# A change to a kernel

A Trainium2 kernel in raw Bass. Each change is traced through the code before it is run; then its result is given, and at the end why.

## The inputs

From the reference program:

~~~python
D_MODEL = 1024
BATCH = 1
SEQ = 1024
DEPTH = 2
DEC_BATCH = 8
DEC_SEQ = 4
PAST_LEN = 1024
PAGE_SIZE = 128
MIX_WIDTH = D_MODEL
M_HEADS = 4
M_DV = (MIX_WIDTH // 2) // M_HEADS
M_DK = M_DV // 2
M_WIDTH = M_HEADS * M_DV
M_CHUNK = 64
GATE_CAP = 15.0
A_HEADS = 4
A_NOPE = 128
A_ROPE = 64
A_DV = (MIX_WIDTH - M_WIDTH) // A_HEADS
A_WIDTH = A_HEADS * A_DV
Q_RANK = 384
KV_RANK = 256
LAT_DIM = KV_RANK + A_ROPE
ROPE_THETA = 10000.0
Q_BLOCK = 128
D_FF = 2816
CONV_W = 3
PLE_DIM = 256
EPS = 1e-6
IN_SIZES = (M_HEADS * M_DK, M_HEADS * M_DK, M_WIDTH, M_WIDTH, M_HEADS, M_HEADS, Q_RANK, KV_RANK, A_ROPE)
kernel_name = 'hymba_mlstm_mla_convffn_step'
~~~

The reference program's inputs, by name, type and shape:

~~~text
x_prompt: float32 [1, 1024, 1024]
x_sample: float32 [8, 4, 1024]
p_prompt: float32 [2, 1, 1024, 256]
p_sample: float32 [2, 8, 4, 256]
cache_mla: float32 [2, 80, 128, 320]
state_mlstm_C: float32 [2, 8, 4, 64, 128]
state_mlstm_n: float32 [2, 8, 4, 64]
state_mlstm_m: float32 [2, 8, 4]
state_ffn_conv: float32 [2, 8, 2, 5632]
page_table: int32 [8, 8]
norm_mix: float32 [2, 1024]
w_in: float32 [2, 1024, 2248]
m_gate_bias: float32 [2, 2, 4]
m_norm: float32 [2, 4, 128]
mla_q_norm: float32 [2, 384]
mla_w_uq: float32 [2, 384, 768]
mla_kv_norm: float32 [2, 256]
mla_w_uk: float32 [2, 256, 4, 128]
mla_w_uv: float32 [2, 256, 4, 128]
w_out: float32 [2, 1024, 1024]
norm_ffn: float32 [2, 1024]
ffn_w_up: float32 [2, 1024, 5632]
ffn_conv: float32 [2, 3, 5632]
ffn_conv_b: float32 [2, 5632]
ffn_w_down: float32 [2, 2816, 1024]
ple_norm: float32 [2, 1024]
ple_w_gate: float32 [2, 1024, 1024]
ple_w_proj: float32 [2, 256, 1024]
final_norm: float32 [1024]
~~~

## The kernel

This version passes the check below. Parts that the changes do not touch are left out, as marked.

~~~python
import contextlib
import math
from contextlib import ExitStack
import numpy as np
import concourse.bass as bass
from concourse import mybir
F32 = mybir.dt.float32
F32R = mybir.dt.float32r
I32 = mybir.dt.int32
ALU = mybir.AluOpType
ACT = mybir.ActivationFunctionType
AXX = mybir.AxisListType.X
P = 128
D_MODEL, SEQ, DEPTH = 1024, 1024, 2
DEC_BATCH, DEC_SEQ, PAGE, N_PAGES = 8, 4, 128, 8
M_HEADS, M_DK, M_DV = 4, 64, 128
A_HEADS, A_NOPE, A_ROPE, A_DV = 4, 128, 64, 128
Q_RANK, KV_RANK = 384, 256
# ... lines 19 to 21 left out
NS = DEC_BATCH * DEC_SEQ
NT = SEQ + NS
# ... lines 24 to 29 left out
SCALE = (A_NOPE + A_ROPE) ** -0.5
NEG = -1.0e30
ROW = N_PAGES * P
RW = PAGE * A_ROPE // P
KW, VW = KV_RANK + RW, KV_RANK
MW = KW + VW
PW = N_PAGES * MW
C_ID, C_PERM, C_ONE, C_ST, C_QK, C_SEL = 0, P, 2 * P, 3 * P, 4 * P, 5 * P
C_MS = C_SEL + 4 * P
C_NEW = C_MS + NS
# ... lines 40 to 48 left out
M_CKV = 0
# ... lines 50 to 53 left out
M_QK = M_QR + 2 * NT
M_KN = M_QK + 2 * NT + TT * 256
M_VT = M_KN + A_HEADS * SEQ
M_CQ = M_VT + SEQ // P * A_HEADS * A_DV
# ... lines 58 to 62 left out
M_CQH = M_SSQ + 4 * TT + 4
# ... lines 64 to 67 left out
X_AT = SLAB - KX * NT
M_PAGES = M_CQ + 4 * SEQ + 8
class Slab:
    def __init__(self, nc, stack):
        self.nc = nc
        stack.enter_context(nc.sbuf_tensor("slab", [P, SLAB], F32))
        self.base = nc.sbuf_base - 4 * SLAB
    def at(self, word, name, shape, dt=F32):
        assert word % 8 == 0 and word + math.prod(shape[1:]) <= SLAB, name
        return self.nc.alloc_sbuf_tensor_at(name, shape, dt, offset=self.base + 4 * word)
    def bump(self, word, end=SLAB):
        def take(name, shape, dt=F32):
            nonlocal word
            got = self.at(word, name, shape, dt)
            word += (math.prod(shape[1:]) + 7) // 8 * 8
            assert word <= end, name
            return got
        return take
# ... lines 86 to 106 left out
def phase(nc, **names):
    ph = Phase(nc, names)
    with nc.Block() as block:
        yield ph, block
    ph.close()
class Chain:
    def __init__(self, eng, sem, base=0):
        self.eng, self.sem, self.base, self.n = eng, sem, base, 0
    def __call__(self, instruction):
        self.n += 1
        instruction.then_inc(self.sem, 1)
        self.eng.wait_ge(self.sem, self.base + self.n)
RING = dict(stage_loaded=2, hi_made=1, lo_made=1)
class WeightRing:
    def __init__(self, take, ph, name, slots=2, stages=None, width=JW, take_parts=None):
        self.ph = ph
        self.stages = slots if stages is None else stages
        self.stage = take(f"{name}_weight_stage", [P, self.stages, width], F32)
        take = take if take_parts is None else take_parts
        self.parts = take(f"{name}_weight_parts", [P, slots, 2, width], F32R)
    def load(self, sp, j, src, width, slot=None, half=None, free=None):
# ... lines 128 to 135 left out
        half = j // self.stages if half is None else half
# ... lines 137 to 163 left out
        self.w_ukv = op["w_ukv"]
        self.w_ukT = op["w_ukT"]
# ... lines 166 to 181 left out
def ds1(i):
    return bass.ds(i, 1)
# ... lines 184 to 187 left out
    at = c * P if c < TT - 1 else NT - P
    return slice(at, at + P)
class Norm:
    def __init__(self, take, ph, core, name, source, scaled_to, gain, out=None):
        self.ph, self.core, self.source, self.scaled_to = ph, core, source, scaled_to
# ... lines 193 to 232 left out
        self.ph, self.core = ph, core
# ... lines 234 to 248 left out
def first_squares(nc, core):
    with ExitStack() as st:
        take = core.slab.bump(0)
        X = take("x_first", [P, KX, NT])
        ph, block = st.enter_context(phase(nc, **SQUARES, x_loaded=KX, x_stored=KX))
        squares = Squares(take, ph, core, "first")
        @block.sync
        def _(sp):
            for k in range(KX):
                sp.dma_start(X[:, k, :], core.x_in[:, k, :]).then_inc(ph["x_loaded"][k], 16)
            for k in range(KX):
                sp.wait_ge(ph["x_loaded"][k], 16)
                sp.dma_start(core.x_dram[:, k, :], X[:, k, :]).then_inc(ph["x_stored"][k], 16)
            for k in range(KX):
                sp.wait_ge(ph["x_stored"][k], 16)
        @block.scalar
        def _(act):
            for g in range(KX * NC):
                if g % NC == 0:
                    act.wait_ge(ph["x_loaded"][g // NC], 16)
                squares.square(act, X, g)
        @block.vector
        def _(dve):
            for g in range(KX * NC):
                squares.add(dve, g)
def final_norm(nc, core, gain):
    with ExitStack() as st:
        take = core.slab.bump(0)
        X = take("x_last", [P, KX, NT])
        ph, block = st.enter_context(phase(nc, **NORM, x_loaded=KX, y_stored=KX))
        norm = Norm(take, ph, core, "final_norm", lambda k: X[:, k, :], lambda k: X[:, k, :], gain)
        @block.sync
        def _(sp):
            for k in range(KX):
                sp.dma_start(X[:, k, :], core.x_dram[:, k, :]).then_inc(ph["x_loaded"][k], 16)
            for k in range(KX):
                sp.wait_ge(ph["hf_made"], k + 1)
                sp.dma_start(core.y_out[:, k, :], X[:, k, :]).then_inc(ph["y_stored"][k], 16)
            for k in range(KX):
                sp.wait_ge(ph["y_stored"][k], 16)
        @block.tensor
        def _(pe):
            norm.sums(pe)
            norm.spread(pe)
        @block.scalar
        def _(act):
            norm.root(act)
            norm.keep(act)
        @block.vector
        def _(dve):
            norm.inverse(dve)
            dve.wait_ge(ph["spread_made"], 3)
            for k in range(KX):
                dve.wait_ge(ph["x_loaded"][k], 16)
                norm.scale(dve, k)
def first_job(pe, ph, ps, W, H, split, groups=2 * NC):
# ... lines 305 to 313 left out
def part(h):
    return slice(64 * (h % 2), 64 * (h % 2) + 64)
# ... lines 316 to 319 left out
    groups, starts = [], []
# ... lines 321 to 326 left out
def mix_projection(nc, core, mem):
    l = core.l
    ckv, kr, cq, qT, kTM, vTM = mem.ckv, mem.kr, mem.cq, mem.qT, mem.kTM, mem.vTM
# ... lines 330 to 336 left out
    B_D, B_A, B_S, B_KT, B_UPD, B_NUM = 3, 4, 5, 7, 7, 3
    with ExitStack() as st:
        slab = core.slab
        H = Halves(slab.at(M_CATM, "h_high", [P, KX, NT], F32R), slab.at(M_CQH, "h_low", [P, KX, NT], F32R))
        sb = slab.bump(M_CQH + KX * NT)
# ... lines 342 to 346 left out
        def view(at, n, pattern=None, rows_=P, **sizes):
# ... lines 348 to 363 left out
        ph, block = st.enter_context(phase(
            nc, **RING, **NORM, mm_done=1, bank_free=1, og_stored=2, ones_made=1, x_loaded=XS,
            gates_loaded=1, gate_act=1, gate_dve=1, gate_tr=1, gate_zeroed=1, m_ready=1, m_stored=1, cwc_made=1,
            state_zeroed=1, bcast_done=1, kT_done=1, s_done=1, num_done=1, upd_done=1, kT_made=1,
            dm_made=1, decay_made=1, qa_made=1, sd_made=1, kw_made=1, den_step=1, h_made=1,
            state_made=1, sq_step=1, state_stored=1))
# ... lines 370 to 372 left out
        ps = core.psum
# ... lines 374 to 418 left out
        def _(pool):
            pool.memset(vTM[:, :, :, M_DV:M_DV + 1], 1.0).then_inc(ph["ones_made"], 1)
            pool.memset(mp[:, :], 0.0).then_inc(ph["gate_zeroed"], 1)
            pool.memset(hS[:], 0.0).then_inc(ph["state_zeroed"], 1)
            pool.memset(ssq[:], 1.0).then_inc(ph["state_zeroed"], 1)
            pool.wait_ge(ph["nlo_made"], KX)
            pool.memset(cwr, 0.0).then_inc(ph["gate_zeroed"], 1)
            pool.wait_ge(ph["gate_tr"], 2)
            pool.wait_ge(ph["gate_act"], 6)
            pool.memset(state, 0.0).then_inc(ph["state_zeroed"], 1)
# ... lines 429 to 728 left out
def mla_prepare(nc, core, mem):
    l = core.l
    at = core.slab.at
    C = SEQ // P
    ckv, kr, cq, qT, kTM, vTM = mem.ckv, mem.kr, mem.cq, mem.qT, mem.kTM, mem.vTM
    rows, cwc, hS, ssq = mem.rows, mem.cwc, mem.hS, mem.ssq
    catm, qn, qr, kn, vt = mem.cat, mem.qn, mem.qr, mem.kn, mem.vt
# ... lines 736 to 747 left out
    take = core.slab.bump(M_KN + 4 * NT)
# ... lines 749 to 764 left out
    B_ROW, B_S, B_SUM, B_OUT = 3, 4, 6, 6
    B_A, KT_ = 7, 8 * NS
# ... lines 767 to 769 left out
    ps = core.psum
    with ExitStack() as st:
        ph, block = st.enter_context(phase(
            nc, **RING, cs_loaded=1, og_loaded=1, c0_loaded=1, ukv_loaded=1, ukv_hi=1, ukv_lo=1,
            sq_made=1, sqq_step=1, sqk_step=1, sums_done=1, rt_made=1, rs_made=1, rb_done=1, scaled=1,
            ahi_made=1, alo_made=1, mm_done=1, bank_free=1, vt_made=1, rot_done=1, rope_step=1, roped=1,
            lat_stored=1, hrt_made=1, hrs_made=1, hn_made=1, otr_done=1, og_made=1, cat_made=1,
            kT_done=1, kT_made=1, s_done=1, step=1, decay_made=1, num_done=1, kwb_made=1, upd_done=1,
# ... lines 778 to 839 left out
        def _(pe):
# ... lines 841 to 920 left out
            def heads_turned(c):
# ... lines 922 to 926 left out
                for h in range(M_HEADS):
                    tr = pe.transpose(ps[:, B_OUT + c % 2, h * P:(h + 1) * P], heads_of(c)[:, h, :], core.ident)
# ... lines 929 to 974 left out
        def _(dve):
            step = Chain(dve, ph["step"])
            sqk_step = Chain(dve, ph["sqk_step"])
            def scale(i):
                src, gain, which, _, _ = tiles[i]
# ... lines 980 to 987 left out
            def low(i):
                src, _, _, hi, lo = tiles[i]
# ... lines 990 to 1009 left out
            def turned(n, bank, dst, c):
                dve.wait_ge(ph["rot_done"], n + 1)
                dve.tensor_tensor(dst[:, chunk(c)], ps[:, bank, 0:CH], cs[:, 1, chunk(c)], ALU.mult)\
                   .then_inc(ph["rope_step"], 1)
# ... lines 1014 to 1089 left out
        def _(act):
            def evacuate(n):
                act.wait_ge(ph["mm_done"], n + 1)
                if n < UQ:
                    t, c = n // NC, n % NC
                    dst = qr[:, t, chunk(c)] if t < 2 else qn[:, t - 2, chunk(c)]
                    act.activation(dst, ps[:, n % NB, 0:CH], ACT.Copy).then_inc(ph["bank_free"], 1)
# ... lines 1097 to 1100 left out
            def high(i):
                src, _, _, hi, _ = tiles[i]
                act.wait_ge(ph["scaled"], i + 1)
                act.activation(hi, src, ACT.Copy).then_inc(ph["ahi_made"], 1)
# ... lines 1105 to 1107 left out
            act.activation(kT[:], ps[:, B_SUM, KT_:KT_ + 2 * NS].rearrange("p (h n) -> p h n", h=2),
                           ACT.Copy).then_inc(ph["kT_made"], 1)
            act.activation(sqc[:], cq[:, 2, :], ACT.Square).then_inc(ph["sq_made"], 1)
            act.wait_ge(ph["step"], 2)
# ... lines 1112 to 1117 left out
            for i, d in enumerate((Q_RANK, KV_RANK)):
                act.activation(rt[:, 0, i, :], ps[:, B_SUM, 16 * i:16 * i + TT], ACT.Sqrt, bias=core.eps,
                               scale=1.0 / d).then_inc(ph["rt_made"], 1)
# ... lines 1121 to 1124 left out
            for n in range(UQ):
# ... lines 1126 to 1132 left out
                if n == 5:
                    ring.hi(act, 2, W, (ph["mm_done"], 6))
                    act.wait_ge(ph["step"], 14)
                    for h in range(M_HEADS):
                        if h:
                            act.wait_ge(ph["sq_step"], h)
                        act.activation(junk[:], hS[0:NS, h, :], ACT.Square,
                                       accum_out=ssq[0:NS, 4 * C + h:4 * C + h + 1]).then_inc(ph["sq_step"], 1)
                    act.wait_ge(ph["sq_step"], M_HEADS)
                    act.activation(hrt[:, 0, 4 * C:4 * TT], ssq[:, 4 * C:4 * TT], ACT.Sqrt, bias=core.eps,
                                   scale=1.0 / M_DV).then_inc(ph["hrt_made"], 1)
            act.wait_ge(ph["ukv_loaded"], 16)
            act.wait_ge(ph["otr_done"], C)
            act.activation(ukvp[:, 0, :], ukv[:], ACT.Copy).then_inc(ph["ukv_hi"], 1)
            act.wait_ge(ph["cat_made"], TT)
            for e in range(KN):
                evacuate(UQ + e)
def load_pages(sp, core, b, dst, loaded, keys=True, values=True):
    ids = [sp.value_load(core.page_ids[0:1, b * N_PAGES + j:b * N_PAGES + j + 1], min_val=0,
                         max_val=core.n_pool - 1) for j in range(N_PAGES)]
    lo, hi = 0 if keys else KW, MW if values else KW
# ... lines 1154 to 1178 stand in the diff
                h, i = blocks[n]
                if n >= 2:
                    pe.wait_ge(ph["exp_done"], n - 1)
                keys = (i + 1) * P
                for c in range(0, keys, 512):
                    w = min(512, keys - c)
                    out = ps[:, 2 * (n % 2) + c // 512, 0:w]
                    pe.matmul(out, qn[:, h, i * P:(i + 1) * P], kn[:, h, c:c + w], start=True, stop=False)
                    mm = pe.matmul(out, qr[part(h), h // 2, i * P:(i + 1) * P], kr[part(h), c:c + w],
                                   start=False, stop=True)
                mm.then_inc(ph["s_done"], 1)
# ... lines 1190 to 1216 stand in the diff
            def transposed(n):
                if n >= 2:
                    act.wait_ge(ph["o_done"], n - 1)
# ... lines 1220 to 1227 stand in the diff
                    act.wait_ge(ph["tr_done"], first_group[n - 1])
                    act.wait_ge(ph["p_made"], n - 1)
                b = n % 2
                act.activation(pr[:, b, 0:(i + 1) * P],
                               ps[:, 2 * b:2 * b + 2, :].rearrange("p b n -> p (b n)")[:, 0:(i + 1) * P],
                               ACT.Exp, bias=mx[:, b, 1:2], scale=SCALE, accum_out=mx[:, b, 2:3])\
# ... lines 1234 to 1242 stand in the diff
                s = ps[:, 2 * b:2 * b + 2, :].rearrange("p b n -> p (b n)")
                dve.wait_ge(ph["s_done"], n + 1)
                dve.tensor_tensor(s[:, i * P:(i + 1) * P], s[:, i * P:(i + 1) * P],
                                  core.const[:, C_QK:C_QK + P], ALU.add).then_inc(ph["masked"], 1)
                dve.wait_ge(ph["masked"], n + 1)
                if n >= 2:
                    dve.wait_ge(ph["rec_step"], n - 1)
                dve.reduce_max(mx[:, b, 0:1], s[:, 0:(i + 1) * P], AXX).then_inc(ph["max_step"], 1)
                dve.wait_ge(ph["max_step"], n + 1)
                dve.tensor_scalar(mx[:, b, 1:2], mx[:, b, 0:1], -SCALE, None, ALU.mult)\
                   .then_inc(ph["neg_made"], 1)
# ... lines 1254 to 1261 stand in the diff
                dve.wait_ge(ph["exp_done"], n + 1)
                dve.reciprocal(mx[:, b, 3:4], mx[:, b, 2:3]).then_inc(ph["rec_step"], 1)
# ... lines 1264 to 1443 stand in the diff
    with ExitStack() as st:
        ph, block = st.enter_context(phase(nc, **RING, **SQUARES, x_loaded=1, chi_made=1, clo_made=1, mm_done=1,
                                           x_made=1))
        take = core.slab.bump(M_QR, X_AT)
        catp = Halves(*(take(f"heads_{part_}", [P, KX, NT], F32R) for part_ in ("high", "low")))
        squares = Squares(take, ph, core, "out_projection")
        ring = WeightRing(take, ph, "out_projection")
        ps = core.psum
        @block.sync
        def _(sp):
            ring.load(sp, 0, core.w_out[ds1(l), 0].rearrange("l p n -> (l p) n"), JW)
            ring.load(sp, 1, core.w_out[ds1(l), 1].rearrange("l p n -> (l p) n"), JW)
            sp.dma_start(X[:], core.x_dram).then_inc(ph["x_loaded"], 16)
            for j in range(2, 4):
                ring.load(sp, j, core.w_out[ds1(l), j].rearrange("l p n -> (l p) n"), JW)
        @block.scalar
        def _(act):
            ring.hi(act, 0, JW)
            for k in range(KX):
                act.activation(catp(0, k), cat[:, k, :], ACT.Copy).then_inc(ph["chi_made"], 1)
            ring.hi(act, 1, JW)
            for j in range(4):
                for g in range(6 * j, 6 * j + 6):
                    act.wait_ge(ph["x_made"], g + 1)
                    squares.square(act, X, g)
                if j + 2 < 4:
                    ring.hi(act, j + 2, JW, (ph["mm_done"], 6 * (j + 1)))
# ... lines 1471 to 1492 left out
        def _(pe):
            pe.wait_ge(ph["lo_made"], 1)
            first_job(pe, ph, ps, ring.parts[:, 0], catp, ph["clo_made"])
            for j in range(1, 4):
                pe.wait_ge(ph["lo_made"], j + 1)
                for t in (2 * j, 2 * j + 1):
                    for c in range(NC):
                        g = NC * t + c
                        if g >= NB:
                            pe.wait_ge(ph["x_made"], g - NB + 1)
                        for k in range(KX):
                            o = k * 256 + (t % 2) * P
                            w = [ring.parts[:, j % 2, i, o:o + P] for i in range(2)]
                            mm = product3(pe, ps[:, g % NB, 0:CH], w, [catp(i, k, chunk(c)) for i in range(2)],
                                          k == 0, k == KX - 1)
                        mm.then_inc(ph["mm_done"], 1)
US = 2 + SEQ
UW = US + DEC_BATCH * (CONV_W - 1 + DEC_SEQ)
def conv_ffn(nc, core, X):
# ... lines 1512 to 1516 left out
    with ExitStack() as st:
        sb = core.slab.bump(0, X_AT)
# ... lines 1519 to 1525 left out
        ph, block = st.enter_context(phase(
            nc, **RING, **NORM, **SQUARES, hist_loaded=1, zeroed=1, mm_done=1, u_free=1, x_made=1, conv_step=1,
            tail_made=1, silu_made=1, g_made=1, ghi_made=1, glo_made=1, tail_stored=1))
# ... lines 1529 to 1532 left out
        ps = core.psum
# ... lines 1534 to 1547 left out
        def _(sp):
            sp.dma_start(hist[:], core.conv_in[ds1(l)].rearrange("l p f b n -> (l p) f b n"))\
              .then_inc(ph["hist_loaded"], 16)
            def load(j, slot, kind, f, free):
                w = core.w_up if kind == "up" else core.w_down
                ring.load(sp, j, w[ds1(l), ds1(f)].rearrange("l f p n -> (l f p) n"), JW, slot=slot, free=free)
            load(0, 0, "up", 0, False)
            load(1, 1, "up", 1, False)
            with sp.Fori(0, BODIES) as m:
                for r, (j, kind, f, _) in enumerate(body(m)):
                    load(j, r % 2, kind, f, True)
            load(3 * STEPS - 1, 0, "down", STEPS - 1, True)
            sp.wait_ge(ph["tail_made"], FT)
            sp.dma_start(core.conv_out[ds1(l)].rearrange("l p f b n -> (l p) f b n"), tail[:])\
              .then_inc(ph["tail_stored"], 16)
            sp.wait_ge(ph["tail_stored"], 16)
# ... lines 1564 to 1581 left out
        def _(act):
            act.wait_ge(ph["hist_loaded"], 16)
            def evacuate(f, g, first=False):
# ... lines 1585 to 1587 left out
                for q in range(2):
# ... lines 1589 to 1592 left out
                    bias = vec[:, ds1(tile + V_CB)]
                    for c in range(NC):
                        act.wait_ge(ph["mm_done"], g + NC * q + c + 1)
                        src = ps[:, NC * q + c, 0:CH]
# ... lines 1597 to 1622 left out
            with act.Fori(0, BODIES) as m:
                jobs = body(m)
                for s in (0, 3):
# ... lines 1626 to 1630 left out
                    ring.hi(act, jc + 1, JW, (ph["mm_done"], gc), slot=(s + 1) % 2,
                            half=m * 3 + 1 + (s + 3) // 2)
# ... lines 1633 to 1747 left out
def layer_embedding(nc, core, X):
    l = core.l
    with ExitStack() as st:
        sb = core.slab.bump(0, X_AT)
# ... lines 1752 to 1756 left out
        ph, block = st.enter_context(phase(nc, **RING, **NORM, **SQUARES, p_loaded=1, phi_made=1, plo_made=1,
                                           mm_done=1, sg_made=1, prod_made=1, x_made=1, x_stored=1))
# ... lines 1759 to 1762 left out
        ps = core.psum
        @block.sync
        def _(sp):
            sp.dma_start(pf[:], core.p_in[ds1(l)].rearrange("l p k n -> (l p) k n")).then_inc(ph["p_loaded"], 16)
            ring.load(sp, 0, core.w_proj[ds1(l)].rearrange("l p n -> (l p) n"), JW)
            for j in range(1, 5):
                ring.load(sp, j, core.w_gate[ds1(l), j - 1].rearrange("l p n -> (l p) n"), JW)
            for k in range(KX):
                sp.wait_ge(ph["x_made"], (k + 1) * NC)
                sp.dma_start(core.x_dram[:, k, :], X[:, k, :]).then_inc(ph["x_stored"], 16)
            sp.wait_ge(ph["x_stored"], 16 * KX)
# ... lines 1774 to 1862 left out
def load_phase(nc, pairs):
    with phase(nc, copied=1) as (ph, block):
        @block.sync
        def _(sp):
            for dst, src in pairs:
                sp.dma_start(dst, src).then_inc(ph["copied"], 16)
            sp.wait_ge(ph["copied"], 16 * len(pairs))
class MixTensors:
    def __init__(self, slab):
        at = slab.at
        self.ckv = at(M_CKV, "ckv", [P, 2, NT])
        self.kr = at(M_KR, "k_rope", [P, NT])
        self.cat = at(M_CATM, "heads_out", [P, KX, NT])
        self.qr = at(M_QR, "a_q_rope", [P, 2, NT])
        self.qT = at(M_QK, "m_q", [P, 2, NT])
        self.kTM = at(M_QK + 2 * NT, "m_k", [P, TT, 256])
        self.qn = at(M_QK, "a_q_nope", [P, A_HEADS, NT])
        self.kn = at(M_KN, "a_k", [P, A_HEADS, SEQ])
        self.vt = at(M_VT, "a_v", [P, SEQ // P, A_HEADS * A_DV])
# ... lines 1882 to 1887 left out
def build_program(nc, operands, n_pool):
    core = Core(operands)
    core.n_pool = n_pool
    core.x_dram = nc.dram_tensor("x_residual", (P, KX, NT), F32).ap()
    core.og_dram = nc.dram_tensor("out_gate", (P, 4, NT), F32).ap()
    with ExitStack() as whole:
        def keep(stack, name, shape, dt=F32):
            return stack.enter_context(nc.sbuf_tensor(name, shape, dt))
        core.psum = whole.enter_context(nc.psum_tensor("psum", [P, 8, 512], F32))
        core.const = keep(whole, "constants", [P, C_N])
        core.vec = keep(whole, "vectors", [P, V_N])
        core.norm = keep(whole, "norm", [P, NT])
        final = keep(whole, "final_gain", [P, KX])
        core.page_ids = keep(whole, "page_ids", [1, DEC_BATCH * N_PAGES], I32)
        core.slab = Slab(nc, whole)
        core.ident = core.const[:, C_ID:C_ID + P]
        core.ones = core.const[:, C_ONE:C_ONE + P]
        core.one_col = core.const[:, C_ONE:C_ONE + 1]
        core.eps = core.const[:, C_EPS:C_EPS + 1]
        load_phase(nc, [(core.const[:], core.const_in), (final[:], core.final_in),
                        (core.page_ids[:], core.page_table)])
        first_squares(nc, core)
        with nc.Fori(0, DEPTH) as l:
            core.l = l
            load_phase(nc, [(core.vec[:], core.vec_in[ds1(l)].rearrange("l p n -> (l p) n"))])
            mem = MixTensors(core.slab)
# ... lines 1914 to 1921 stand in the diff
            layer_embedding(nc, core, X)
        final_norm(nc, core, final)
def shape_constants():
    c = np.zeros((P, C_N), np.float32)
    i = np.arange(P)
    c[:, C_ID:C_ID + P] = np.eye(P)
    half = A_ROPE // 2
    swap = (i // A_ROPE) * A_ROPE + (i % A_ROPE + half) % A_ROPE
# ... lines 1930 to 1956 left out
def tiles(w, width):
    L, K, N = w.shape
# ... lines 1959 to 1965 left out
def kernel(**inputs):
# ... lines 1967 to 1969 left out
    L = DEPTH
    const, cos_sin, reset = shape_constants()
# ... lines 1972 to 1986 left out
    uk, uv = w["mla_w_uk"], w["mla_w_uv"]
    w_ukv = np.concatenate([tiles(uk.reshape(L, KV_RANK, -1), 512)[:, 0],
# ... lines 1989 to 1992 left out
    for at, name in ((V_MIX, "norm_mix"), (V_FFN, "norm_ffn"), (V_PLE, "ple_norm"), (V_QN, "mla_q_norm"),
                     (V_KVN, "mla_kv_norm")):
# ... lines 1995 to 2004 left out
    C = w["state_mlstm_C"].reshape(L, DEC_BATCH, 2, 2, M_DK, M_DV)
# ... lines 2006 to 2015 left out
        "w_ukT": uk.transpose(0, 3, 2, 1), "w_out": tiles(w["w_out"], 256),
# ... lines 2017 to 2060 left out
~~~

## The check

Each version is built for the chip and then run in the instruction-level simulator with its race detector on. The run must end, and the outputs must be finite and agree with the reference within bounds. A version can fail by a data race, a semaphore race, a deadlock, NaN or inf, wrong values, a read of memory that it has not written, or a refusal by the build. The simulator fills memory that was never written with NaN and refuses most reads of bytes that still belong to an earlier tile.

## Change 1, to the kernel above

~~~diff
--- before.py
+++ after.py
@@ -1154,25 +1154,65 @@
     for j, page in enumerate(ids):
         src = core.cache[ds1(core.l), ds1(page), :, lo:hi].rearrange("l g p n -> (l g p) n")
         sp.dma_start(dst[:, j * MW + lo:j * MW + hi], src).then_inc(loaded, 16)
-def mla_prompt(nc, core, kr, qn, qr, kn, vt, cat, pages):
+def mla_attend(nc, core, ckv, kr, qn, qr, kn, vt, cat, pages):
+    l = core.l
+    at = core.slab.at
+    RQ = 32
+    QT = SEQ // P
+    FIRST, GAP = QT, 11
+    B_TR, B_OUT, B_SAMPLE = 4, 6, 7
     with ExitStack() as st:
         take = core.slab.bump(M_CQ, M_PAGES)
         pr = take("probs", [P, 2, SEQ])
         pT = take("probs_T", [P, 2, SEQ])
         mx = take("softmax_rows", [P, 2, 4])
+        ukT = at(M_CKV, "w_uk_T", [P, A_HEADS, KV_RANK])
+        uv = at(M_CKV + NT, "w_uv", [P, 2, A_HEADS * A_DV])
+        spr = at(M_QK, "probs_s", [P, ROW + NS])
+        o = at(M_QK, "o_latent", [P, KV_RANK])
+        spT = at(M_KN, "probs_s_T", [P, N_PAGES, P])
+        oT = at(M_KN, "o_latent_T", [P, 2, P])
+        take = core.slab.bump(M_PAGES + 4 * PW)
+        qc = take("q_absorbed", [P, 4, DEC_BATCH, RQ])
+        latn = take("new_latents", [NS, KV_RANK])
+        spTn = take("probs_new_T", [NS, P])
+        smx = take("softmax_rows_s", [P, 4])
         ph, block = st.enter_context(phase(
-            nc, s_done=1, masked=1, max_step=1, neg_made=1,
-            exp_done=1, rec_step=1, p_made=1, tr_done=1, pt_made=1, o_done=1, o_used=1, pages_loaded=1))
+            nc, s_done=1, masked=1, max_step=1, neg_made=1, exp_done=1, rec_step=1, p_made=1, tr_done=1, pt_made=1,
+            o_done=1, o_used=1, w_loaded=1, pages_loaded=4, keys_loaded=4, latents_loaded=4, zeroed=1, ql_done=1,
+            q_made=1, new_done=1, new_made=1, past_done=1, past_made=1, row_step=1, sexp_done=1, str_done=1,
+            spt_made=1, so_done=1, so_made=1, oT_done=1, oT_made=1, ha_done=1, ha_made=1))
         ps = core.psum
-        QT = SEQ // P
+        bank = ps[:, B_SAMPLE, :]
         blocks = [(h, i) for h in range(A_HEADS) for i in range(QT)]
         groups = [[(n, j0, min(j0 + 4, i + 1)) for j0 in range(0, i + 1, 4)] for n, (h, i) in enumerate(blocks)]
         first_group = np.cumsum([0] + [len(g) for g in groups]).tolist()
+        def quarter(q):
+            return slice(32 * q, 32 * q + 32)
+        def page_slot(q):
+            return pages[q][:].rearrange("p (j n) -> p j n", j=N_PAGES)
         @block.sync
         def _(sp):
-            for b in range(len(pages)):
-                load_pages(sp, core, b, pages[b], ph["pages_loaded"])
-            sp.wait_ge(ph["pages_loaded"], len(pages) * N_PAGES * 16)
+            sp.dma_start(ukT[:], core.w_ukT[ds1(l)].rearrange("l p h r -> (l p) h r")).then_inc(ph["w_loaded"], 16)
+            for b in range(4):
+                load_pages(sp, core, b, pages[b], ph["pages_loaded"][b])
+            sp.dma_start(uv[:].rearrange("p k n -> p (k n)"),
+                         core.w_ukv[ds1(l), :, 1024:2048].rearrange("l p n -> (l p) n")).then_inc(ph["w_loaded"], 16)
+            sp.wait_ge(ph["past_done"], 2)
+            for q in range(4):
+                load_pages(sp, core, 4 + q, pages[q], ph["keys_loaded"][q], values=False)
+            sp.wait_ge(ph["so_done"], 1)
+            for q in range(4):
+                load_pages(sp, core, 4 + q, pages[q], ph["latents_loaded"][q], keys=False)
+        @block.gpsimd
+        def _(pool):
+            pool.memset(qc[:], 0.0).then_inc(ph["zeroed"], 1)
+            pool.wait_ge(ph["zeroed"], 1)
+            for h in range(A_HEADS):
+                for i in range(2):
+                    pool.tensor_copy(qc[part(i), 2 + i, :, 4 * h:4 * h + 4],
+                                     qr[part(h), h // 2, SEQ:NT].rearrange("p (b t) -> p b t", b=DEC_BATCH))\
+                        .then_inc(ph["q_made"], 1)
         @block.tensor
         def _(pe):
             def scores(n):
@@ -1190,27 +1230,125 @@
             def values(n):
                 h, i = blocks[n]
                 pe.wait_ge(ph["pt_made"], first_group[n + 1])
-                if n >= 2:
-                    pe.wait_ge(ph["o_used"], n - 1)
+                if n:
+                    pe.wait_ge(ph["o_used"], n)
                 for j in range(i + 1):
-                    mm = pe.matmul(ps[:, 6 + n % 2, 0:P], vt[:, j, h * P:(h + 1) * P],
+                    mm = pe.matmul(ps[:, B_OUT, 0:P], vt[:, j, h * P:(h + 1) * P],
                                    pT[:, n % 2, j * P:(j + 1) * P], start=(j == 0), stop=(j == i))
                 mm.then_inc(ph["o_done"], 1)
+            def turned(n):
+                pe.wait_ge(ph["p_made"], n + 1)
+                for m, (_, j0, j1) in enumerate(groups[n]):
+                    q = first_group[n] + m
+                    if q >= 2:
+                        pe.wait_ge(ph["pt_made"], q - 1)
+                    for j in range(j0, j1):
+                        tr = pe.transpose(ps[:, B_TR + q % 2, (j - j0) * P:(j - j0 + 1) * P],
+                                          pr[:, n % 2, j * P:(j + 1) * P], core.ident)
+                    tr.then_inc(ph["tr_done"], 1)
+            def absorbed():
+                pe.wait_ge(ph["w_loaded"], 16)
+                for h in range(A_HEADS):
+                    for r in range(2):
+                        mm = pe.matmul(bank[:, (2 * h + r) * NS:(2 * h + r + 1) * NS],
+                                       ukT[:, h, r * P:(r + 1) * P], qn[:, h, SEQ:NT], start=True, stop=True)
+                for r in range(2):
+                    mm = pe.transpose(bank[0:NS, 256 + r * P:256 + (r + 1) * P], ckv[:, r, SEQ:NT], core.ident)
+                mm.then_inc(ph["ql_done"], 1)
+            def new_scores(gr):
+                if gr:
+                    pe.wait_ge(ph["ha_made"], gr)
+                else:
+                    pe.wait_ge(ph["q_made"], 11)
+                for k in range(3):
+                    for q in range(4):
+                        src = ckv[:, k, SEQ:NT] if k < 2 else kr[:, SEQ:NT]
+                        mm = pe.matmul(bank[quarter(q), 0:NS], qc[:, k, 4 * gr + q, :], src,
+                                       start=(k == 0), stop=(k == 2))
+                mm.then_inc(ph["new_done"], 1)
+            def past_scores(gr, c):
+                if c:
+                    pe.wait_ge(ph["past_made"], 2 * gr + 1)
+                else:
+                    pe.wait_ge(ph["new_made"], gr + 1)
+                    for q in range(4):
+                        pe.wait_ge(ph["keys_loaded" if gr else "pages_loaded"][q], 16 * N_PAGES)
+                for k in range(4):
+                    for q in range(4):
+                        s = bank[quarter(q), :].rearrange("p (j n) -> p j n", j=4)
+                        keys = page_slot(q)[:, 4 * c:4 * c + 4]
+                        if k < 2:
+                            mm = pe.matmul(s, qc[:, k, 4 * gr + q, :], keys[:, :, k * P:(k + 1) * P],
+                                           start=(k == 0), stop=False)
+                        else:
+                            mm = pe.matmul(s[:, :, (k - 2) * RW:(k - 1) * RW], qc[:, k, 4 * gr + q, :],
+                                           keys[:, :, KV_RANK:KW], start=False, stop=(k == 3))
+                mm.then_inc(ph["past_done"], 1)
+            def probs_turned(gr, i):
+                if i:
+                    pe.wait_ge(ph["spt_made"], 3 * gr + i)
+                else:
+                    pe.wait_ge(ph["sexp_done"], gr + 1)
+                if i < 2:
+                    for j in range(4 * i, 4 * i + 4):
+                        mm = pe.transpose(bank[:, j % 4 * P:(j % 4 + 1) * P], spr[:, j * P:(j + 1) * P], core.ident)
+                else:
+                    mm = pe.matmul(bank[0:NS, 0:P], spr[:, ROW:ROW + NS], core.ident, start=True, stop=True)
+                mm.then_inc(ph["str_done"], 1)
+            def past_values(gr, half):
+                if half == 0:
+                    pe.wait_ge(ph["spt_made"], 3 * gr + 3)
+                    if gr:
+                        for q in range(4):
+                            pe.wait_ge(ph["latents_loaded"][q], 16 * N_PAGES)
+                for j in range(4 * half, 4 * half + 4):
+                    for q in range(4):
+                        pe.matmul(bank[quarter(q), 0:VW], spT[:, j, quarter(q)],
+                                  page_slot(q)[:, j, KW:MW], start=(j == 0), stop=False)
+                if half:
+                    for q in range(4):
+                        mm = pe.matmul(bank[quarter(q), 0:VW], spTn[:, quarter(q)], latn[:], start=False, stop=True)
+                    mm.then_inc(ph["so_done"], 1)
+            def latents_turned(gr):
+                pe.wait_ge(ph["so_made"], gr + 1)
+                for r in range(2):
+                    mm = pe.transpose(bank[:, r * P:(r + 1) * P], o[:, r * P:(r + 1) * P], core.ident)
+                mm.then_inc(ph["oT_done"], 1)
+            def heads(gr):
+                pe.wait_ge(ph["oT_made"], gr + 1)
+                pe.wait_ge(ph["w_loaded"], 32)
+                for h in range(A_HEADS):
+                    for r in range(2):
+                        src = oT[:, r, :].rearrange("p (b n) -> p b n", b=4)[:, :, 4 * h:4 * h + 4]
+                        mm = pe.matmul(bank[:, h * 16:(h + 1) * 16].rearrange("p (b n) -> p b n", b=4),
+                                       uv[:, r, h * A_DV:(h + 1) * A_DV], src, start=(r == 0), stop=(r == 1))
+                mm.then_inc(ph["ha_done"], 1)
+            def sample(n):
+                gr, s = divmod(n - FIRST, GAP)
+                if n == 1:
+                    absorbed()
+                if not 0 <= gr < 2:
+                    return
+                if s == 0:
+                    new_scores(gr)
+                elif s in (1, 2):
+                    past_scores(gr, s - 1)
+                elif s in (4, 5, 6):
+                    probs_turned(gr, s - 4)
+                elif s in (7, 8):
+                    past_values(gr, s - 7)
+                elif s == 9:
+                    latents_turned(gr)
+                elif s == 10:
+                    heads(gr)
             scores(0)
             for n in range(len(blocks)):
                 if n + 1 < len(blocks):
                     scores(n + 1)
                 if n:
                     values(n - 1)
-                pe.wait_ge(ph["p_made"], n + 1)
-                for m, (_, j0, j1) in enumerate(groups[n]):
-                    q = first_group[n] + m
-                    if q >= 2:
-                        pe.wait_ge(ph["pt_made"], q - 1)
-                    for j in range(j0, j1):
-                        tr = pe.transpose(ps[:, 4 + q % 2, (j - j0) * P:(j - j0 + 1) * P],
-                                          pr[:, n % 2, j * P:(j + 1) * P], core.ident)
-                    tr.then_inc(ph["tr_done"], 1)
+                sample(n)
+                turned(n)
             values(len(blocks) - 1)
         @block.scalar
         def _(act):
@@ -1220,8 +1358,41 @@
                 for m, (_, j0, j1) in enumerate(groups[n]):
                     q = first_group[n] + m
                     act.wait_ge(ph["tr_done"], q + 1)
-                    act.activation(pT[:, n % 2, j0 * P:j1 * P], ps[:, 4 + q % 2, 0:(j1 - j0) * P], ACT.Copy)\
+                    act.activation(pT[:, n % 2, j0 * P:j1 * P], ps[:, B_TR + q % 2, 0:(j1 - j0) * P], ACT.Copy)\
                        .then_inc(ph["pt_made"], 1)
+            def absorbed():
+                act.wait_ge(ph["ql_done"], 1)
+                act.wait_ge(ph["zeroed"], 1)
+                src = bank[:, 0:256].rearrange("p (h r b t) -> p r h b t", h=A_HEADS, r=2, b=DEC_BATCH)
+                for r in range(2):
+                    act.activation(qc[:, r, :, 0:4 * A_HEADS].rearrange("p b (h t) -> p h b t", h=A_HEADS),
+                                   src[:, r], ACT.Copy).then_inc(ph["q_made"], 1)
+                act.activation(latn[:], bank[0:NS, 256:512], ACT.Copy).then_inc(ph["q_made"], 1)
+            def sample(n):
+                gr, s = divmod(n - FIRST, GAP)
+                if n == 1:
+                    absorbed()
+                if not 0 <= gr < 2:
+                    return
+                if s in (1, 2):
+                    act.wait_ge(ph["past_done"], 2 * gr + s)
+                    act.activation(spr[:, 512 * (s - 1):512 * s], bank, ACT.Copy).then_inc(ph["past_made"], 1)
+                elif s == 3:
+                    act.wait_ge(ph["row_step"], 3 * gr + 2)
+                    act.wait_ge(ph["past_made"], 2 * gr + 2)
+                    act.activation(spr[:], spr[:], ACT.Exp, bias=smx[:, 1:2], scale=SCALE, accum_out=smx[:, 2:3])\
+                       .then_inc(ph["sexp_done"], 1)
+                elif s in (4, 5):
+                    act.wait_ge(ph["str_done"], 3 * gr + s - 3)
+                    act.activation(spT[:, 4 * (s - 4):4 * (s - 3), :], bank.rearrange("p (j n) -> p j n", j=4), ACT.Copy)\
+                       .then_inc(ph["spt_made"], 1)
+                elif s == 6:
+                    act.wait_ge(ph["str_done"], 3 * gr + 3)
+                    act.activation(spTn[:], bank[0:NS, 0:P], ACT.Copy).then_inc(ph["spt_made"], 1)
+                elif s == 9:
+                    act.wait_ge(ph["oT_done"], gr + 1)
+                    act.activation(oT[:], bank[:, 0:2 * P].rearrange("p (r n) -> p r n", r=2), ACT.Copy)\
+                       .then_inc(ph["oT_made"], 1)
             for n, (h, i) in enumerate(blocks):
                 act.wait_ge(ph["neg_made"], n + 1)
                 if n >= 2:
@@ -1234,9 +1405,11 @@
                    .then_inc(ph["exp_done"], 1)
                 if n:
                     transposed(n - 1)
+                sample(n)
             transposed(len(blocks) - 1)
         @block.vector
         def _(dve):
+            row_step = Chain(dve, ph["row_step"])
             def maxima(n):
                 h, i = blocks[n]
                 b = n % 2
@@ -1254,8 +1427,32 @@
             def output(n):
                 h, i = blocks[n]
                 dve.wait_ge(ph["o_done"], n + 1)
-                dve.tensor_copy(cat[:, 4 + h, i * P:(i + 1) * P], ps[:, 6 + n % 2, 0:P])\
+                dve.tensor_copy(cat[:, 4 + h, i * P:(i + 1) * P], ps[:, B_OUT, 0:P])\
                    .then_inc(ph["o_used"], 1)
+            def sample(n):
+                gr, s = divmod(n - FIRST, GAP)
+                if not 0 <= gr < 2:
+                    return
+                if s == 0:
+                    dve.wait_ge(ph["new_done"], gr + 1)
+                    dve.tensor_tensor(spr[:, ROW:ROW + NS], bank[:, 0:NS],
+                                      core.const[:, C_NEW + gr * NS:C_NEW + (gr + 1) * NS], ALU.add)\
+                       .then_inc(ph["new_made"], 1)
+                elif s == 3:
+                    dve.wait_ge(ph["past_made"], 2 * gr + 2)
+                    dve.wait_ge(ph["new_made"], gr + 1)
+                    row_step(dve.reduce_max(smx[:, 0:1], spr[:], AXX))
+                    row_step(dve.tensor_scalar(smx[:, 1:2], smx[:, 0:1], -SCALE, None, ALU.mult))
+                elif s == 4:
+                    dve.wait_ge(ph["sexp_done"], gr + 1)
+                    row_step(dve.reciprocal(smx[:, 3:4], smx[:, 2:3]))
+                elif s == 8:
+                    dve.wait_ge(ph["so_done"], gr + 1)
+                    dve.tensor_scalar(o[:], bank[:, 0:VW], smx[:, 3:4], None, ALU.mult).then_inc(ph["so_made"], 1)
+                elif s == 10:
+                    dve.wait_ge(ph["ha_done"], gr + 1)
+                    dve.tensor_copy(cat[:, 4:8, SEQ + 16 * gr:SEQ + 16 * (gr + 1)],
+                                    bank[:, 0:64].rearrange("p (h n) -> p h n", h=4)).then_inc(ph["ha_made"], 1)
             maxima(0)
             for n, (h, i) in enumerate(blocks):
                 b = n % 2
@@ -1264,180 +1461,13 @@
                 dve.wait_ge(ph["rec_step"], n + 1)
                 dve.tensor_scalar(pr[:, b, 0:(i + 1) * P], pr[:, b, 0:(i + 1) * P], mx[:, b, 3:4], None,
                                   ALU.mult).then_inc(ph["p_made"], 1)
+                if n >= 2:
+                    output(n - 2)
                 if n + 1 < len(blocks):
                     maxima(n + 1)
-                if n >= 2:
-                    output(n - 2)
+                sample(n)
             output(len(blocks) - 2)
             output(len(blocks) - 1)
-def mla_sample(nc, core, ckv, kr, qn, qr, cat, pages):
-    l = core.l
-    RQ = 32
-    with ExitStack() as st:
-        sb = core.slab.bump(M_KN, M_CQ)
-        slots = pages + [sb("pages_last", [P, PW])]
-        SL = len(slots)
-        def quarter(q):
-            return slice(32 * q, 32 * q + 32)
-        def page_slot(b):
-            return slots[b % SL][:].rearrange("p (j n) -> p j n", j=N_PAGES)
-        ukT = sb("w_uk_T", [P, A_HEADS, KV_RANK])
-        uv = sb("w_uv", [P, 2, A_HEADS * A_DV])
-        qc = sb("q_absorbed", [P, 4, DEC_BATCH, RQ])
-        latn = sb("new_latents", [NS, KV_RANK])
-        o = sb("o_latent", [P, KV_RANK])
-        sb = core.slab.bump(M_CQ, M_PAGES)
-        pr = sb("probs_s", [P, ROW + NS])
-        pT = sb("probs_s_T", [P, N_PAGES + 1, P])
-        mx = sb("softmax_rows_s", [P, 4])
-        oT = sb("o_latent_T", [P, 2, P])
-        ph, block = st.enter_context(phase(
-            nc, w_loaded=1, pages_loaded=5, latents_loaded=3, zeroed=1, ql_done=1, q_made=1,
-            new_done=1, new_made=1, s_done=1, stepd=1, exp_done=1, tr_done=1, pt_made=1, o_done=1,
-            o_made=1, oT_done=1, oT_made=1, ha_done=1, ha_made=1))
-        ps = core.psum
-        @block.sync
-        def _(sp):
-            sp.dma_start(ukT[:], core.w_ukT[ds1(l)].rearrange("l p h r -> (l p) h r")).then_inc(ph["w_loaded"], 16)
-            sp.dma_start(uv[:].rearrange("p k n -> p (k n)"),
-                         core.w_ukv[ds1(l), :, 1024:2048].rearrange("l p n -> (l p) n")).then_inc(ph["w_loaded"], 16)
-            for b in range(len(pages), SL):
-                load_pages(sp, core, b, slots[b], ph["pages_loaded"][b])
-            for b in range(SL, DEC_BATCH):
-                sp.wait_ge(ph["s_done"], b - SL + 1)
-                load_pages(sp, core, b, slots[b % SL], ph["pages_loaded"][b % SL], values=False)
-            for b in range(SL, DEC_BATCH):
-                sp.wait_ge(ph["o_done"], b - SL + 1)
-                load_pages(sp, core, b, slots[b % SL], ph["latents_loaded"][b % SL], keys=False)
-        @block.gpsimd
-        def _(pool):
-            pool.memset(qc[:], 0.0).then_inc(ph["zeroed"], 1)
-        @block.tensor
-        def _(pe):
-            pe.wait_ge(ph["w_loaded"], 32)
-            for h in range(A_HEADS):
-                for r in range(2):
-                    mm = pe.matmul(ps[:, 7, (2 * h + r) * NS:(2 * h + r + 1) * NS],
-                                   ukT[:, h, r * P:(r + 1) * P], qn[:, h, SEQ:NT], start=True, stop=True)
-            mm.then_inc(ph["ql_done"], 1)
-            for r in range(2):
-                tr = pe.transpose(ps[:, 6, r * P:(r + 1) * P], ckv[:, r, NT - P:NT], core.ident)
-            tr.then_inc(ph["new_done"], 1)
-            pe.wait_ge(ph["q_made"], 16)
-            for gr in range(2):
-                SB = 3 * gr
-                for b in range(max(len(pages), 4 * gr), 4 * gr + 4):
-                    pe.wait_ge(ph["pages_loaded"][b % SL], 16 * N_PAGES)
-                for c in range(2):
-                    for k in range(4):
-                        for q in range(4):
-                            b = 4 * gr + q
-                            s = ps[quarter(q), SB + c, :].rearrange("p (j n) -> p j n", j=4)
-                            if k < 2:
-                                pe.matmul(s, qc[:, k, b, :], page_slot(b)[:, 4 * c:4 * c + 4, k * P:(k + 1) * P],
-                                          start=(k == 0), stop=False)
-                            else:
-                                pe.matmul(s[:, :, (k - 2) * RW:(k - 1) * RW], qc[:, k, b, :],
-                                          page_slot(b)[:, 4 * c:4 * c + 4, KV_RANK:KW],
-                                          start=False, stop=(k == 3))
-                for k in range(3):
-                    for q in range(4):
-                        src = ckv[:, k, SEQ:NT] if k < 2 else kr[:, SEQ:NT]
-                        mm = pe.matmul(ps[quarter(q), SB + 2, 0:NS], qc[:, k, 4 * gr + q, :], src,
-                                       start=(k == 0), stop=(k == 2))
-                        if k == 2:
-                            mm.then_inc(ph["s_done"], 1)
-                pe.wait_ge(ph["stepd"], 5 * gr + 5)
-                if gr:
-                    pe.wait_ge(ph["pt_made"], 3)
-                else:
-                    pe.wait_ge(ph["new_made"], 1)
-                for j in range(N_PAGES):
-                    tr = pe.transpose(ps[:, 6 + j // 4, (j % 4) * P:(j % 4 + 1) * P],
-                                      pr[:, j * P:(j + 1) * P], core.ident)
-                    if j % 4 == 3:
-                        tr.then_inc(ph["tr_done"], 1)
-                pe.matmul(ps[0:NS, SB + 1, 0:P], pr[:, ROW:ROW + NS], core.ident, start=True, stop=True)\
-                  .then_inc(ph["tr_done"], 1)
-                pe.wait_ge(ph["pt_made"], 3 * gr + 3)
-                for b in range(max(SL, 4 * gr), 4 * gr + 4):
-                    pe.wait_ge(ph["latents_loaded"][b % SL], 16 * N_PAGES)
-                for j in range(N_PAGES):
-                    for q in range(4):
-                        pe.matmul(ps[quarter(q), SB, 0:VW], pT[:, j, quarter(q)],
-                                  page_slot(4 * gr + q)[:, j, KW:MW], start=(j == 0), stop=False)
-                for q in range(4):
-                    pe.matmul(ps[quarter(q), SB, 0:VW], pT[0:NS, N_PAGES, quarter(q)], latn[:],
-                              start=False, stop=True).then_inc(ph["o_done"], 1)
-                pe.wait_ge(ph["o_made"], gr + 1)
-                for r in range(2):
-                    tr = pe.transpose(ps[:, SB + 2, r * P:(r + 1) * P], o[:, r * P:(r + 1) * P], core.ident)
-                tr.then_inc(ph["oT_done"], 1)
-                pe.wait_ge(ph["oT_made"], gr + 1)
-                for h in range(A_HEADS):
-                    for r in range(2):
-                        src = oT[:, r, :].rearrange("p (b n) -> p b n", b=4)[:, :, 4 * h:4 * h + 4]
-                        mm = pe.matmul(ps[:, SB, h * 16:(h + 1) * 16].rearrange("p (b n) -> p b n", b=4),
-                                       uv[:, r, h * A_DV:(h + 1) * A_DV], src, start=(r == 0), stop=(r == 1))
-                mm.then_inc(ph["ha_done"], 1)
-        @block.scalar
-        def _(act):
-            act.wait_ge(ph["ql_done"], 1)
-            act.wait_ge(ph["zeroed"], 1)
-            for h in range(A_HEADS):
-                for r in range(2):
-                    act.activation(qc[:, r, :, 4 * h:4 * h + 4],
-                                   ps[:, 7, (2 * h + r) * NS:(2 * h + r + 1) * NS]
-                                   .rearrange("p (b t) -> p b t", b=DEC_BATCH), ACT.Copy)\
-                       .then_inc(ph["q_made"], 1)
-                for i in range(2):
-                    act.activation(qc[part(i), 2 + i, :, 4 * h:4 * h + 4],
-                                   qr[part(h), h // 2, SEQ:NT].rearrange("p (b t) -> p b t", b=DEC_BATCH),
-                                   ACT.Copy).then_inc(ph["q_made"], 1)
-            act.wait_ge(ph["new_done"], 1)
-            act.activation(latn[:], ps[P - NS:P, 6, 0:2 * P], ACT.Copy).then_inc(ph["new_made"], 1)
-            for gr in range(2):
-                SB = 3 * gr
-                act.wait_ge(ph["stepd"], 5 * gr + 3)
-                if gr:
-                    act.wait_ge(ph["tr_done"], 3)
-                act.activation(pr[:], ps[:, SB:SB + 3, :].rearrange("p b n -> p (b n)")[:, 0:ROW + NS],
-                               ACT.Exp, bias=mx[:, 1:2], scale=SCALE, accum_out=mx[:, 2:3])\
-                   .then_inc(ph["exp_done"], 1)
-                if gr:
-                    act.wait_ge(ph["o_done"], 4)
-                for i in range(2):
-                    act.wait_ge(ph["tr_done"], 3 * gr + i + 1)
-                    act.activation(pT[:, 4 * i:4 * i + 4, :],
-                                   ps[:, 6 + i, :].rearrange("p (j n) -> p j n", j=4), ACT.Copy)\
-                       .then_inc(ph["pt_made"], 1)
-                act.wait_ge(ph["tr_done"], 3 * gr + 3)
-                act.activation(pT[0:NS, N_PAGES, :], ps[0:NS, SB + 1, 0:P], ACT.Copy)\
-                   .then_inc(ph["pt_made"], 1)
-                act.wait_ge(ph["oT_done"], gr + 1)
-                act.activation(oT[:], ps[:, SB + 2, 0:2 * P].rearrange("p (r n) -> p r n", r=2), ACT.Copy)\
-                   .then_inc(ph["oT_made"], 1)
-        @block.vector
-        def _(dve):
-            step = Chain(dve, ph["stepd"])
-            for gr in range(2):
-                SB = 3 * gr
-                s = ps[:, SB:SB + 3, :].rearrange("p b n -> p (b n)")
-                dve.wait_ge(ph["s_done"], 4 * (gr + 1))
-                step(dve.tensor_tensor(s[:, ROW:ROW + NS], s[:, ROW:ROW + NS],
-                                       core.const[:, C_NEW + gr * NS:C_NEW + (gr + 1) * NS], ALU.add))
-                step(dve.reduce_max(mx[:, 0:1], s[:, 0:ROW + NS], AXX))
-                step(dve.tensor_scalar(mx[:, 1:2], mx[:, 0:1], -SCALE, None, ALU.mult))
-                dve.wait_ge(ph["exp_done"], gr + 1)
-                step(dve.reciprocal(mx[:, 3:4], mx[:, 2:3]))
-                step(dve.tensor_scalar(pr[:], pr[:], mx[:, 3:4], None, ALU.mult))
-                dve.wait_ge(ph["o_done"], 4 * (gr + 1))
-                if gr:
-                    dve.wait_ge(ph["oT_done"], 1)
-                dve.tensor_copy(o[:], ps[:, SB, 0:VW]).then_inc(ph["o_made"], 1)
-                dve.wait_ge(ph["ha_done"], gr + 1)
-                dve.tensor_copy(cat[:, 4:8, SEQ + 16 * gr:SEQ + 16 * (gr + 1)],
-                                ps[:, SB, 0:64].rearrange("p (h n) -> p h n", h=4)).then_inc(ph["ha_made"], 1)
 def out_projection(nc, core, cat, X):
     l = core.l
     NB = 8
@@ -1914,8 +1944,7 @@
             mix_projection(nc, core, mem)
             mla_prepare(nc, core, mem)
             pages = [core.slab.at(M_PAGES + i * PW, f"pages_{i}", [P, PW]) for i in range(4)]
-            mla_prompt(nc, core, mem.kr, mem.qn, mem.qr, mem.kn, mem.vt, mem.cat, pages)
-            mla_sample(nc, core, mem.ckv, mem.kr, mem.qn, mem.qr, mem.cat, pages)
+            mla_attend(nc, core, mem.ckv, mem.kr, mem.qn, mem.qr, mem.kn, mem.vt, mem.cat, pages)
             X = core.slab.at(X_AT, "x", [P, KX, NT])
             out_projection(nc, core, mem.cat, X)
             conv_ffn(nc, core, X)
~~~

### Trace

1. The diff, hunk by hunk.
 - `mla_prompt` becomes `mla_attend`. It adds `ukT` at M_CKV, `uv` at M_CKV + NT, `spr` and `o` at M_QK, `spT` and `oT` at M_KN, and `qc`, `latn`, `spTn`, `smx` after M_PAGES + 4*PW. The phase gains semaphores.
 - sync: DMAs on `w_loaded`, `pages_loaded[0..3]`, `keys_loaded`, `latents_loaded`.
 - gpsimd: memset of `qc`, then eight copies from `qr`.
 - tensor: block outputs use bank 6 only; sample work uses bank 7, spread over iterations n = 1, 8..18, 19..29.
 - scalar and vector: matching `sample(n)`; on vector `output(n - 2)` moves before `maxima(n + 1)`.
 - `mla_sample` and its call go.

2. Does the aliasing destroy live data? `ukT` is 4*256 = 1024 words over `ckv[:, 0, 0:1024]`; `uv` is 2*512 = 1024 words over `ckv[:, 1, 0:1024]`. Columns SEQ:NT (1024..1055) survive, and the printed reads of `ckv` use only those. `spr` is 1024+32 = 1056 words, exactly `qn[:, 0, :]`. Its first write is on vector at n = 8 after `new_done`. PE issued `scores(7)` at n = 6 and `absorbed()` at n = 1, and matmuls complete in program order, so head 0 is finished. `spT` is 1024 words over `kn[:, 0, :]`, first written at n = 12. These close. Whether the earlier phase finished storing `ckv` lies in omitted lines.

3. Do `o` and `oT` collide with their twins? `o` covers `spr[:, 0:256]` and is written after `so_done`, behind the transposes of `spr`. In group 1, `spr[:, 0:512]` is rewritten after `past_done` >= 3, behind `latents_turned(0)` on PE. `oT` covers `spT[:, 0:2]`, written after `oT_done`; `spT` is rewritten after `str_done` >= 4, behind `heads(0)`. Closed.

4. Space. `probs`, `probs_T` and `softmax_rows` take 2048+2048+8 = 4104 words = 4*SEQ+8, exactly up to M_PAGES. PW = 8*576 = 4608. The tail takes 1024+256+128+8 = 1416 words. SLAB is in omitted lines, so this total cannot be formed.

5. Single output bank 6: does it race or deadlock? `values(n)` waits `o_used` >= n, meaning `output(n-1)` is done. At PE iteration n, `values(n-1)` needs `output(n-2)`, which vector runs in iteration n after `exp_done` >= n+1. That exp needs only `scores(n)`, issued at PE iteration n-1, and `maxima(n)`. `output(n-2)` needs `values(n-2)`, from PE iteration n-1. With the move ahead of `maxima(n+1)` there is no cycle. At n = 31 the two trailing outputs follow the same order.

6. Bank 7, group 0. `new_scores` waits `q_made` 11: pool gives 4*2 = 8, scalar gives 3, so the target is the complete total and scalar has read the bank. Vector reads, then `new_made` frees it for `past_scores(0,0)`; `past_made` 1 frees it for the second half; `sexp_done` 1 follows both copies; `spt_made` 1 and 2 separate the transposes; `spt_made` 3 precedes `past_values`; `so_made`, `oT_made`, `ha_made` separate the rest. Group 1 starts on `ha_made` 1. Each handover is closed by a wait.

7. Accumulation. In `past_scores`, k = 0 with `start` covers 512 columns of one quadrant, and q changes the quadrant, so by the Trainium skill's page on PSUM the groups do not clear each other's bits. `past_values` splits a group over n = 15 and n = 16, but nothing else touches bank 7 between. Closed.

8. Cross-engine waits within one iteration. At s = 3 (n = 11) scalar waits `row_step` 2 from vector's `sample(11)`. Vector first needs `exp_done` 12, issued earlier by scalar, and `s_done` 13, from PE's `scores(12)` at the start of its iteration 11. No cycle. At s = 9 scalar waits `oT_done` from PE's sample of that iteration, which needs `pt_made` of the preceding `transposed(n-1)`, already issued by scalar. Group 1 ends at n = 29, below 32. `row_step` is 3 per group, so the wait 3*gr+2 is right.

9. Engine legality. Pool touches only SBUF, `qc` and `qr`. Its copies may start at partition 64 on the input and 0 on the output; the Trainium skill does not say that this is refused. The memset is waited on through `zeroed`. The scalar copy into `qc` has dims h, b, t with strides 4, 32, 1, matching source strides 64, 4, 1.

10. Page DMAs. `pages_loaded[q]` receives eight DMAs of 16, and PE waits 16*8 = 128, the complete total. `keys_loaded` and `latents_loaded` are also one semaphore per slot with complete totals. Key reloads wait `past_done` 2, latent reloads wait `so_done` 1. Closed.

11. `w_loaded` is one semaphore with two DMAs. Sync issues `ukT` with `.then_inc(ph["w_loaded"], 16)`, then 32 page DMAs, then `uv` with `.then_inc(ph["w_loaded"], 16)`. PE's `absorbed()` runs at n = 1 with `pe.wait_ge(ph["w_loaded"], 16)` and then reads `ukT`. Does anything keep the `uv` DMA from being in flight at that wait? Between the two issues, sync runs only `value_load` and `dma_start` lines; the first `sp.wait_ge` is on `past_done`, after the `uv` issue. Nothing holds `uv` behind completion of `ukT` or behind PE's wait.

12. Can the value 16 then be ambiguous? The Trainium skill's page on DMA says that a DMA's 16 increments come from engines finishing independently, that two DMAs in flight on one semaphore can satisfy a wait before the first has fully landed, and that completion on an issuing engine is not FIFO. So 16 can consist of some increments from `ukT` and some from `uv`. The intervening page DMAs make this unlikely in time but order nothing. The removed code used `pe.wait_ge(ph["w_loaded"], 32)`, the complete total, before its first read; the change splits the wait into 16 and 32. The later wait of 32 in `heads` is sound. The wait of 16 can be met by different increments.

13. Forecast. Buffers, bank 7, the single output bank and the progress of the engines close on printed waits. The slab total stays unseen. The one fault that follows from printed lines is the wait for 16 on `w_loaded`, met at n = 1 in the first layer, before any sample result exists. The missing order is structural, on every schedule. The consequent possible stale read of `ukT` ranks behind it, as it depends on timing. A semaphore race is the expected first report.

Verdict before the run: it fails with a semaphore race (chance of passing: 12 in 100).

### Result

The version failed with a semaphore race.

~~~text
SemaphoreRace: SP (I-4602) increments semaphore 220:w_loaded_0 from 16 to 32 and is not ordered after PE (I-5719)'s wait for it >= 16, which can be met by SP (I-4081) (incremented it to 16) and also by this update: on hardware the wait may pass after either.
~~~

## Trying a fix

Steps 11 and 12 found this. Semaphore 220 is `w_loaded`: SP I-4081 is the `ukT` load, SP I-4602 the `uv` load, which carries 16 to 32, and PE I-5719 is the wait in `absorbed()`. A wait on SP before the `uv` load supplies the order.

~~~diff
--- before.py
+++ after.py
@@ -1197,4 +1197,5 @@
             for b in range(4):
                 load_pages(sp, core, b, pages[b], ph["pages_loaded"][b])
+            sp.wait_ge(ph["w_loaded"], 16)
             sp.dma_start(uv[:].rearrange("p k n -> p (k n)"),
                          core.w_ukv[ds1(l), :, 1024:2048].rearrange("l p n -> (l p) n")).then_inc(ph["w_loaded"], 16)
~~~

The `uv` increments now follow all of `ukT`'s 16, so PE's wait for 16 can be met only by `ukT`, and its wait for 32 stays the full total. No semaphore or space is added. SP waits only on its own earlier DMA, so no cycle arises. The other printed waits count full totals or are followed by ordered increments. A second fault hidden in the sample work, or wrong values, remains the risk. Chance of passing: 80 in 100.

The patched version passed the check.

The pass confirms that SP's new wait for 16 supplies the missing order; the patched version was not run on a chip. It cures the fault while both loads stay on `w_loaded`. It gives up having `uv` in flight with `ukT`, and holds SP there until `ukT` has landed. The page loads are issued ahead of the wait and keep their overlap. The risk of a second fault that the forecast named did not show in this check.

## Why change 1 failed

For a wait for at least a count, an increment that the wait did not count is safe when it is ordered after the wait, or after the increments that the wait counted. Here it was neither. The removed `mla_sample` also put both loads on `w_loaded`, but its only wait was `pe.wait_ge(ph["w_loaded"], 32)`, the full total, before any read. On a chip `ukT` could be read half loaded.

The trace in hindsight. The forecast was right, and steps 11 and 12 decided it.

One step overstates. Step 5 says that the exp of block n needs only `scores(n)` and `maxima(n)`; for n >= 2 scalar also waits there on `tr_done` for `first_group[n - 1]` and on `p_made` for n - 1. Both come from block n - 2 and earlier, so its finding of no cycle stands.

Step 2 left the earlier phase's `ckv` stores, and step 4 the slab total, to omitted lines. Step 9 allowed the Pool copies between different start partitions without a rule that permits them. The patched version keeps the same buffers, bank 7 schedule, single output bank and Pool copies, so its pass settles those doubts for this check, not for the chip. The stale read of `ukT` that step 13 ranks second goes with the same repair.

To carry over. When a change splits one wait for the full total of two DMAs into a partial wait and a later full one, check whether something orders the second DMA after the partial wait or after the first DMA's completion; if nothing does, make the issuer wait for the first DMA before it issues the second, or give each DMA its own semaphore.
